# A change to a kernel

A Trainium2 kernel in raw Bass. Each change is traced through the code before it is run; then its result is given, and at the end why.

## The inputs

From the reference program:

~~~python
D_MODEL = 1024
BATCH = 1
SEQ = 512
DEPTH = 2
RET_HEADS = 4
RET_QK_DIM = D_MODEL // RET_HEADS
RET_V_DIM = 2 * RET_QK_DIM
RET_QK_W = RET_HEADS * RET_QK_DIM
RET_V_W = RET_HEADS * RET_V_DIM
RET_CHUNK = 128
ROPE_BASE = 10000.0
SB_HEADS = 16
SB_DIM = 64
SB_W = SB_HEADS * SB_DIM
SB_BLOCK = 128
D_FF = 4 * D_MODEL
N_MOD = 6
EPS = 1e-6
GN_EPS = 1e-5
IN_SPLITS = (RET_QK_W, RET_QK_W, RET_V_W, RET_V_W, SB_W, SB_W, SB_W, D_MODEL, D_MODEL)
IN_W = sum(IN_SPLITS)
kernel_name = "hybrid_retention_stickbreaking_gated_block"
_drawn_inputs = setup_inputs
def setup_inputs(seed: int = 0) -> dict:
    key = jax.random.key(seed)
    ks = jax.random.split(key, 16)
    f32 = jnp.float32
    def w(k, shape, fan_in):
        return jax.random.normal(k, shape, f32) * (fan_in ** -0.5)
    def gain(k, shape):
        return 1.0 + 0.02 * jax.random.normal(k, shape, f32)
    return {
        "x": jax.random.normal(ks[0], (BATCH, SEQ, D_MODEL), f32),
        "c": jax.random.normal(ks[1], (BATCH, D_MODEL), f32),
        "norm_mix_g": gain(ks[2], (DEPTH, D_MODEL)),
        "w_in": w(ks[3], (DEPTH, D_MODEL, IN_W), D_MODEL),
        "w_ret_out": w(ks[4], (DEPTH, RET_V_W, D_MODEL), RET_V_W),
        "w_sb_out": w(ks[5], (DEPTH, SB_W, D_MODEL), SB_W),
        "w_mix_out": w(ks[6], (DEPTH, D_MODEL, D_MODEL), D_MODEL),
        "norm_mlp_g": gain(ks[7], (DEPTH, D_MODEL)),
        "w_up": w(ks[8], (DEPTH, D_MODEL, D_FF), D_MODEL),
        "w_down": w(ks[9], (DEPTH, D_FF, D_MODEL), D_FF),
        "w_ada": w(ks[10], (DEPTH, D_MODEL, N_MOD * D_MODEL), D_MODEL),
        "b_ada": 0.02 * jax.random.normal(ks[11], (DEPTH, N_MOD * D_MODEL), f32),
        "final_g": gain(ks[12], (D_MODEL,)),
    }
def setup_inputs(seed=0):
    import zlib
    import numpy as np
    out = dict(_drawn_inputs(seed))
    spreads = {}
    factors = {'norm_mix_g': 3.283, 'norm_mlp_g': 2.876, 'final_g': 2.878}
    for name, (base, spread) in spreads.items():
        noise = np.random.default_rng([zlib.crc32(name.encode()), seed]).standard_normal(out[name].shape)
        drawn = base * np.exp(spread * noise) if base else spread * noise
        out[name] = __import__('jax').numpy.asarray(drawn.astype(out[name].dtype))
    for name, factor in factors.items():
        out[name] = (out[name] * factor).astype(out[name].dtype)
    return out
~~~

## The kernel

This version passes the check below. Parts that the changes do not touch are left out, as marked.

~~~python
import math
from contextlib import ExitStack
import numpy as np
import concourse.bass as bass
from concourse import mybir
P = 128
D = 1024
OUT_ORDER = [(t + 2 * pair, half) for pair in range(2) for half in range(2) for t in range(2)]
SEQ = 512
DEPTH = 2
KT = D // P
TB = SEQ // P
UNIT = 256
IN_W = 11264
RET_HEADS, RET_QK, RET_V = 4, 256, 512
SB_HEADS, SB_DIM = 16, 64
SB_GROUPS = SB_HEADS * SB_DIM // UNIT
# ... lines 18 to 24 left out
RET_LOOPS = RET_HEADS // 2
RET_PAIRS = 8
SB_FIRST = RET_LOOPS * RET_PAIRS * 2
SB_LOOP = SB_FIRST + 3
# ... lines 29 to 41 left out
ADA_BATCH = 4
# ... lines 43 to 49 left out
OFF = [0, 512, 1024, 896]
WID = [SEQ - P * j for j in range(TB)]
# ... lines 52 to 54 left out
HALVES = (slice(0, HALF), slice(HALF, SEQ))
NORM_STEPS = 2 * KT
BIG = 3.0e38
class Chain:
    def __init__(self, eng, sem):
        self.eng, self.sem, self.base, self.count = eng, sem, 0, 0
    def mark(self, ins):
        ins.then_inc(self.sem, 1)
        self.count += 1
    def settle(self):
        self.eng.wait_ge(self.sem, self.base + self.count)
    def link(self, ins):
        self.mark(ins)
        self.settle()
def hybrid_trunk(nc, x, c, norm_mix_g, w_in, w_ret_out, w_sb_out, w_mix_out, norm_mlp_g,
# ... lines 70 to 72 left out
    ds = bass.ds
    EXP_LN = "natural_log_exp_and_others"
    ctx = ExitStack()
    with ctx:
        def sb(name, shape, dt=f32):
            return ctx.enter_context(nc.sbuf_tensor(name, shape, dt))
        def sem(name):
            return ctx.enter_context(nc.semaphore(name))
        x_T = sb("x_T", [P, KT, SEQ])
        h_hi = sb("h_hi", [P, KT, SEQ], f32r)
        h_lo = sb("h_lo", [P, KT, SEQ], f32r)
        y_base = nc.sbuf_base
        y_hi = sb("y_hi", [P, KT, SEQ], f32r)
        y_lo = sb("y_lo", [P, KT, SEQ], f32r)
        first_y = nc.alloc_sbuf_tensor_at("first_y", [P, 2, KT, SEQ], f32, offset=y_base)
        ya = sb("ya", [P, KT, SEQ])
        w_raw = sb("w_raw", [P, 2, KT, UNIT])
        w_hi = sb("w_hi", [P, 4, KT, P], f32r)
        w_lo = sb("w_lo", [P, 4, KT, P], f32r)
        slab = sb("slab", [P, 4 * CAUSAL])
        WORK = 9216
# ... lines 94 to 99 stand in the diff
        upto = sb("upto", [P, P])
        before = sb("before", [P, P + 1])
        mod = sb("mod", [P, (DEPTH * MODS + 2) * KT])
        vecs = sb("vecs", [P, 6, KT])
        c_act = sb("c_act", [P, KT])
        one_c = sb("one_c", [P, 1])
        lane_c = sb("lane_c", [P, 1])
        n_scale = sb("n_scale", [P, 2 * DEPTH * KT])
        n_shift = sb("n_shift", [P, 2 * DEPTH * KT])
        eps_c = sb("eps_c", [P, 1])
        gn_eps_c = sb("gn_eps_c", [P, 1])
        def part(at, *shape):
            n = math.prod(shape)
            assert at + n <= WORK
            v = work[:, at:at + n]
            if len(shape) == 2:
                v = v.rearrange("p (a b) -> p a b", a=shape[0])
            if len(shape) == 3:
                v = v.rearrange("p (a b c) -> p a b c", a=shape[0], b=shape[1])
            return v
        row_sum = part(4096, 2, SEQ)
        c_lane = part(5120, KT, LANE)
        rows = part(8192, P)
        ada_raw = slab[:, 0:2 * KT * UNIT].rearrange("p (s k n) -> p s k n", s=2, k=KT)
        ada_sum = slab[:, 2 * KT * UNIT:(2 * KT + ADA_BATCH) * UNIT].rearrange("p (s n) -> p s n", s=ADA_BATCH)
        first_raw = (part(0, KT, SEQ), slab[:, 0:KT * SEQ].rearrange("p (k n) -> p k n", k=KT),
                     first_y[:, 0, :, :], first_y[:, 1, :, :])
        x_tok = ya[:, :, :].rearrange("p a b -> p (a b)").rearrange("p (t d) -> p t d", t=TB)
        qk = part(0, 4, SEQ)
        v_lo = y_lo[:, 4:8, :]
        g_ret = part(4096, TB, SEQ)
        p_ret = part(P_AT, CAUSAL)
        p_hi = y_hi[:, 4:8, :].rearrange("p a b -> p (a b)")[:, 0:CAUSAL]
        rope_t = part(8192, 2, SEQ)
        rot = part(7680, SEQ)
        gated_t = rot
        stats = sb("stats", [P, TB, 6])
        moments = sb("moments", [P, TB, 2])
# ... lines 138 to 145 stand in the diff
        gate_t = part(8704, SEQ)
        sg = part(0, KT, SEQ)
        merged_t = part(4096, 2, SEQ)
# ... lines 149 to 159 stand in the diff
        at_layer = (part(6144, 2, SEQ), part(7168, SEQ))
        at_mlp = (part(0, 2, SEQ), part(1024, SEQ))
        TAIL_BANKS = (4, 5)
        def rstd_of(t):
            return att[:, t, 0:HALF]
        def scaled(g):
            return att[:, 2 + g % 2, 0:HALF]
        def tail_late(j):
            return att[:, TAIL_BANKS[j], 0:HALF]
        def turned_out(t, half):
            return proj[:, half, :] if t == 0 else att[:, (2, 4, 0)[t - 1] + half, :]
# ... lines 171 to 173 left out
        ADA_BANK = RET_BANKS[2]
        def row_at(i):
            return OFF[TB - 1 - i]
        def row_wid(i):
            return P * (i + 1)
        def scores_of(a):
            return att_flat[:, 3 * a * SEQ:3 * a * SEQ + CAUSAL]
        rows_in, consts_in = sem("rows_in"), sem("consts_in")
        x_in, out_stored = sem("x_in"), sem("out_stored")
        first_in = [sem(f"first_in{i}") for i in range(FIRST_PAIRS)]
        ada_in = [sem("ada_in0"), sem("ada_in1")]
        ada_summed, ada_turned, ada_taken = sem("ada_summed"), sem("ada_turned"), sem("ada_taken")
        rows_done, rows_copied = sem("rows_done"), sem("rows_copied")
        first_turned, first_taken = sem("first_turned"), sem("first_taken")
        decay_in, rope_in = sem("decay_in"), sem("rope_in")
        raw_in = [sem("raw_in0"), sem("raw_in1")]
        consts_made, vecs_turned, vecs_ready = sem("consts_made"), sem("vecs_turned"), sem("vecs_ready")
        x_turned, x_ready, x_ready_dve = sem("x_turned"), sem("x_ready"), sem("x_ready_dve")
        c_sig, c_ready, c_spread, mods_ready = sem("c_sig"), sem("c_ready"), sem("c_spread"), sem("mods_ready")
        hi_ready, lo_ready = sem("hi_ready"), sem("lo_ready")
        proj_done = sem("proj_done")
        bank_free = [sem("bank_free0"), sem("bank_free1")]
        squared, sq_used, ms_done, rstd_ready = sem("squared"), sem("sq_used"), sem("ms_done"), sem("rstd_ready")
        x_normed, h_half, h_ready = sem("x_normed"), sem("h_half"), sem("h_ready")
        tail_done, tail_added = sem("tail_done"), sem("tail_added")
        qk_rotated = sem("qk_rotated")
        scores_done, probs_ready, ret_done = sem("scores_done"), sem("probs_ready"), sem("ret_done")
        v_half, probs_made, probs_half = sem("v_half"), sem("probs_made"), sem("probs_half")
        moments_ready, ret_rstd_ready, ret_normed = (
            sem("moments_ready"), sem("ret_rstd_ready"), sem("ret_normed"))
        ret_turned, ret_gated, sig_ready = sem("ret_turned"), sem("ret_gated"), sem("sig_ready")
# ... lines 205 to 211 stand in the diff
        y_turned, y_stored, y_stored_dve = (
            sem("y_turned"), sem("y_stored"), sem("y_stored_dve"))
        dve_own, act_own = sem("dve_own"), sem("act_own")
        def tiles(w):
            return w.rearrange("l (k p) n -> p l k n", p=P)
        win_v, wret_v, wsb_v, wmix_v, wup_v, wdown_v, wada_v = map(
            tiles, (w_in, w_ret_out, w_sb_out, w_mix_out, w_up, w_down, w_ada))
        block = ctx.enter_context(nc.Block())
        @block.sync
        def _(sp):
# ... lines 222 to 224 left out
            def load_ada(layer, i, k):
                if k < ADA_BATCH:
                    src = wada_v[:, ds(layer, 1), :, ds((ADA_FIRST + k) * UNIT + i * (ADA_LOOP * UNIT), UNIT)]
                else:
                    src = wada_v[:, ds((layer + i) % DEPTH, 1), :, ds((i + 1) % RET_LOOPS * (ADA_LOOP * UNIT) + (k - ADA_BATCH) * UNIT, UNIT)]
# ... lines 230 to 235 left out
            for i in range(FIRST_PAIRS):
                for part_of in range(2):
                    col = part_of * D + i * UNIT
                    sp.dma_start(first_raw[i][:, :, part_of * UNIT:(part_of + 1) * UNIT],
                                 wada_v[:, 0:1, :, col:col + UNIT].rearrange("p l k n -> p (l k) n")).then_inc(first_in[i], 16)
                if i == 0:
                    load(0, 0, win_v[:, 0:1, :, RQ:RQ + UNIT])
            load(0, 1, win_v[:, 0:1, :, RK:RK + UNIT])
            for layer in range(DEPTH):
                l1 = ds(layer, 1)
# ... lines 246 to 284 left out
            sp.wait_ge(out_stored, 16 * TB)
        @block.gpsimd
        def _(pool):
# ... lines 288 to 303 left out
            pool.sem_inc(lo_ready, LO_CREDIT)
            with pool.Fori(0, UNITS // 2) as v:
                for s in range(4):
                    pool.wait_ge(hi_ready, 4 * v + s + 1)
                    for part_of in range(4):
                        ks = slice(2 * part_of, 2 * part_of + 2)
                        ins = pool.tensor_tensor(w_lo[:, s, ks, :], w_raw[:, s // 2, ks, P * (s % 2):P * (s % 2 + 1)],
                                                 w_hi[:, s, ks, :], ALU.subtract)
                    ins.then_inc(lo_ready, 1)
        @block.scalar
        def _(act):
# ... lines 315 to 329 left out
            for k in range(KT):
                if k % 2:
                    act.wait_ge(x_turned, k + 1)
                    act.activation(x_T[:, k, :], att[:, k % 6, :], ACT.Copy).then_inc(x_ready, 1)
# ... lines 334 to 337 left out
            def split_weights(pair, unit, j, part_of=None):
                s = unit % 2
                if part_of != 1:
                    act.wait_ge(raw_in[s], 16 * (pair + unit // 2 + 1))
                ks = slice(0, KT) if part_of is None else slice(KT // 2 * part_of, KT // 2 * (part_of + 1))
                ins = act.activation(w_hi[:, 2 * s + j, ks, :], w_raw[:, s, ks, P * j:P * (j + 1)], ACT.Copy)
                if part_of != 0:
                    ins.then_inc(hi_ready, 1)
            def products(pair, unit, j):
                act.wait_ge(proj_done, 4 * pair + 2 * unit + j + 1)
            def added(pair, unit, half):
                act.wait_ge(bank_free[half], 2 * pair + unit + 2)
            def root(n, t):
# ... lines 351 to 353 left out
                act.activation(rstd, rstd, ACT.Exp, scale=-0.5).then_inc(rstd_ready, 1)
            def copy_rows(i):
                act.wait_ge(rows_done, i + 1)
                act.activation(row_sum[:, i % 2, :], att[:, 4 + i % 2, :], ACT.Copy).then_inc(rows_copied, 1)
            def first_root():
                act.wait_ge(ms_done, 2)
                own.link(act.activation(att[:, 0, :], att[:, 0, :], ACT.Ln, bias=eps_c[:, :]))
                act.activation(att[:, 0, :], att[:, 0, :], ACT.Exp, scale=-0.5).then_inc(rstd_ready, 2)
# ... lines 362 to 366 left out
            def high_half(n, g):
# ... lines 368 to 371 left out
                act.activation(h_hi[:, k, HALVES[t]], scaled(g), ACT.Identity,
                               bias=n_shift[:, ds(KT * n + k, 1)]).then_inc(h_half, 1)
# ... lines 374 to 395 left out
            def sigmoid(dst, src):
                ins = act.activation(dst, src, ACT.Sigmoid)
                act.preload_act_table_set(EXP_LN)
                return ins
            for layer in range(DEPTH):
# ... lines 401 to 414 left out
                for i in range(RET_LOOPS):
                    pair = first + RET_PAIRS * i
                    for j in range(2):
                        head = 4 * layer + 2 * i + j
                        u = 6 * j
                        for unit in (u, u + 1):
                            for half in range(2):
                                products(pair, unit, half)
                                if unit == u and half == 0:
                                    act.dma_start(decay_t[:, :], decay[:, ds(2 * i + j, 1), :].rearrange("p a n -> p (a n)")
                                                  ).then_inc(decay_in, 16)
                                split_weights(pair, unit + 2, half)
                        for unit in (u + 2, u + 3):
                            for half in range(2):
                                products(pair, unit, half)
                                col = UNIT * (unit - u - 2)
                                act.activation(v_hi[:, 2 * half:2 * half + 2, col:col + UNIT],
                                               proj[:, half, :].rearrange("p (a n) -> p a n", a=2),
                                               ACT.Copy).then_inc(v_half, 1)
                            for half in range(2):
                                split_weights(pair, unit + 2, half)
                        for n, j in enumerate((0, 1, 3, 2)):
                            act.wait_ge(probs_made, 4 * head + n + 1)
                            act.activation(p_hi[:, OFF[j]:OFF[j] + WID[j]], p_ret[:, OFF[j]:OFF[j] + WID[j]],
                                           ACT.Copy).then_inc(probs_half, 1)
                        for n in range(4):
                            if n == 2:
                                act.preload_act_table_set(EXP_LN)
                                act.wait_ge(moments_ready, head + 1)
                                own.link(act.activation(ret_rstd[:, :], moments[:, :, 1], ACT.Ln, bias=gn_eps_c[:, :],
                                                        scale=1.0 / RET_V))
                                act.activation(ret_rstd[:, :], ret_rstd[:, :], ACT.Exp,
                                               scale=-0.5).then_inc(ret_rstd_ready, 1)
                            unit, half = u + 4 + n // 2, n % 2
                            products(pair, unit, half)
                            act.activation(g_ret[:, n, :], proj[:, half, :], ACT.Sigmoid).then_inc(sig_ready, 1)
                            split_weights(pair, unit + 2, half)
                        act.preload_act_table_set(EXP_LN)
                    for unit in range(12, 16):
# ... lines 454 to 470 stand in the diff
                    products(pair, unit, half)
                    sigmoid(dst, proj[:, half, :]).then_inc(done, 1)
                    split_weights(pair, unit + 2, half)
                def logs(n):
                    for a in range(2):
                        act.wait_ge(z_done, 2 * n + a + 1)
                        own.link(act.activation(terms[:, a, :], scores_of(a), ACT.Abs))
                        own.link(act.activation(terms[:, a, :], terms[:, a, :], ACT.Exp, scale=-1.0))
                        act.activation(terms[:, a, :], terms[:, a, :], ACT.Ln, bias=1.0).then_inc(log_ready, 1)
                def weights(n, a):
                    act.wait_ge(logits_ready, 2 * n + a + 1)
                    act.activation(logits[:, a, :], logits[:, a, :], ACT.Exp).then_inc(weights_exp, 1)
                def head_pair_out(n, tile):
# ... lines 484 to 496 stand in the diff
                    for half in range(2):
                        act.wait_ge(gate_used, 8 * layer + 2 * g + half + 1)
                        products(pair, at, half)
                        act.activation(gate_t, proj[:, half, :], ACT.Sigmoid).then_inc(bank_free[half], 1)
                        if half == 0:
                            split_weights(pair, at + 2, 0)
                    act.preload_act_table_set(EXP_LN)
# ... lines 504 to 516 stand in the diff
                        split_weights(pair, at + 4, 0)
                        products(pair, at + 2, 1)
                        act.activation(sg[:, 3, :], proj[:, 1, :], ACT.Sigmoid).then_inc(bank_free[1], 1)
                        act.preload_act_table_set(EXP_LN)
                        weights(n + 1, 0)
                        split_weights(pair, at + 4, 1)
                        weights(n + 1, 1)
                        gate(pair, at + 3, 0, sg[:, 4, :], bank_free[0])
                        gate(pair, at + 3, 1, sg[:, 5, :], bank_free[1])
                    else:
                        store_v(pair, at + 2, 0)
                        weights(n + 1, 0)
                        store_v(pair, at + 2, 1)
                        for half in range(2):
                            split_weights(pair, at + 4, half)
                        weights(n + 1, 1)
                        for half in range(2):
                            store_q(pair, at + 3, half)
                    head_pair_out(n + 1, ds(2 * g + 1, 1))
                for g in range(SB_GROUPS - 1):
                    group(first + 2 * g, g, SB_LOOP, False)
                group(first, SB_GROUPS - 1, SB_LAST, True)
                for half in range(2):
                    gate(first, GB_LAST, half, sg[:, 6 + half, :], bank_free[half])
                for m in range(4):
                    for half in range(2):
                        act.wait_ge(merged_sum, KT * layer + 2 * m + half + 1)
                        act.activation(h_hi[:, 2 * m + half, :], merged_t[:, half, :], ACT.Copy).then_inc(merged_half, 1)
                        split_weights(first, SB_OUT + m + 2, half)
                for m in range(3):
                    for half in range(2):
                        products(first, MIX + m, half)
                        split_weights(first, MIX + m + 2, half)
# ... lines 550 to 554 left out
                def up(pair, f):
                    for m in range(4):
                        for half in range(2):
                            k = 2 * m + half
                            products(pair, MLP + m, half)
                            act.activation(relu_t[:, half, :], proj[:, half, :], ACT.Relu).then_inc(bank_free[half], 1)
                            act.wait_ge(u_ready, KT * (4 * layer + f) + k + 1)
                            act.activation(y_hi[:, k, :], u_t[:, half, :], ACT.Copy).then_inc(u_half, 1)
# ... lines 563 to 583 left out
            for n, (t, half) in enumerate(OUT_ORDER):
                if n % 2 == 1:
                    act.wait_ge(y_turned, n + 1)
                    act.activation(x_tok[:, t, SEQ * half:SEQ * (half + 1)], turned_out(t, half), ACT.Copy).then_inc(y_stored, 1)
        @block.tensor
        def _(pe):
# ... lines 590 to 625 left out
            def first_products(ks):
                for j in range(2):
                    if ks[0] == 0:
                        pe.wait_ge(lo_ready, j + 1 + LO_CREDIT)
                        pe.wait_ge(bank_free[j], 1)
# ... lines 631 to 664 left out
            def half_unit(pair, unit, j, hi, lo, tile_ready=None, between=None):
                slot = 2 * (unit % 2) + j
                pe.wait_ge(lo_ready, 4 * pair + 2 * unit + j + 1 + LO_CREDIT)
                pe.wait_ge(bank_free[j], 2 * pair + unit + 1)
# ... lines 669 to 680 left out
            def first_unit(pair, unit, hi, lo, tile_ready, steps):
                k0 = 0
                for step in steps:
                    for j in range(2):
                        slot = 2 * (unit % 2) + j
                        if k0 == 0:
                            pe.wait_ge(lo_ready, 4 * pair + 2 * unit + j + 1 + LO_CREDIT)
                            pe.wait_ge(bank_free[j], 2 * pair + unit + 1)
# ... lines 689 to 697 left out
            def token_unit(pair, unit):
                slot = 2 * (unit % 2)
                pe.wait_ge(lo_ready, 4 * pair + 2 * unit + 2 + LO_CREDIT)
                for t in range(TB):
                    if t % 2 == 0:
                        pe.wait_ge(bank_free[t // 2], 2 * pair + unit + 1)
# ... lines 704 to 716 left out
            def tail_unit(n, pair, unit, hi, lo, buffers):
                for t in range(2):
                    for j in range(2):
                        slot = 2 * (unit % 2) + j
                        if t == 0:
                            pe.wait_ge(lo_ready, 4 * pair + 2 * unit + j + 1 + LO_CREDIT)
                            pe.wait_ge(bank_free[j], 2 * pair + unit + 1)
                        dst = proj[:, j, HALVES[0]] if t == 0 else tail_late(j)
# ... lines 725 to 731 left out
            def normed_unit(n, pair, unit, buffers):
                for t in range(2):
                    k0 = 0
                    for step in (1, 1, 1, 1, 1, 1, 1, 1) if t == 0 else (1, 1, 1, 1, 4):
                        for j in range(2):
                            slot = 2 * (unit % 2) + j
                            if t == k0 == 0:
                                pe.wait_ge(lo_ready, 4 * pair + 2 * unit + j + 1 + LO_CREDIT)
                                pe.wait_ge(bank_free[j], 2 * pair + unit + 1)
# ... lines 741 to 751 left out
            for layer in range(DEPTH):
                first = layer * LAYER_PAIRS
                for i in range(RET_LOOPS):
                    pair = first + RET_PAIRS * i
                    for h in range(2):
# ... lines 757 to 767 left out
                        for j in range(TB):
                            for half in range(2):
                                last = pe.matmul(att_flat[:, OFF[j]:OFF[j] + WID[j]],
                                                 qk[:, 2 + half, P * j:P * (j + 1)], qk[:, half, P * j:SEQ],
# ... lines 772 to 777 left out
                        pe.wait_ge(bank_free[1], 2 * pair + u + 5)
                        for t in range(TB):
# ... lines 780 to 783 left out
                            for j in range(t + 1):
                                at = OFF[j] + P * (t - j)
                                for n, (p, v) in enumerate(((p_hi, v_hi), (p_hi, v_lo), (p_lo, v_hi))):
# ... lines 787 to 790 left out
                        pe.wait_ge(ret_normed, 4 * head + TB)
                        for e in range(4):
                            for t in range(TB):
                                last = pe.transpose(att[:, TURNED_BANKS[e], P * t:P * (t + 1)],
                                                    qk[:, t, P * e:P * (e + 1)], ident[:, :])
                            last.then_inc(ret_turned, 1)
                        half_unit(pair, u + 5, 1, h_hi, h_lo)
                    def gated_ready(k):
                        pe.wait_ge(ret_gated, 4 * (4 * layer + 2 * i) + k + 1)
                    first_unit(pair, 12, y_hi, y_lo, gated_ready, (4, 4))
                    for m in range(1, 4):
# ... lines 802 to 820 stand in the diff
                        for i in range(j, TB):
                            at = 3 * a * SEQ + OFF[j] + P * (i - j)
                            last = pe.transpose(att_flat[:, at:at + P],
                                                logits[:, a, row_at(i) + P * j:row_at(i) + P * (j + 1)], ident[:, :])
                    last.then_inc(weights_turned, 1)
                def outputs(n, tile):
                    pe.wait_ge(weights_ready, 2 * n + 2)
                    for j in range(TB):
# ... lines 829 to 835 stand in the diff
                whole_unit(first, SB_FIRST, h_hi, h_lo)
                token_unit(first, SB_FIRST + 1)
# ... lines 838 to 852 stand in the diff
                        token_unit(pair, at + 2)
                    half_unit(pair, at + 3, 0, h_hi, h_lo)
                    turn_weights(n + 1, 0)
                    half_unit(pair, at + 3, 1, h_hi, h_lo, between=lambda: turn_weights(n + 1, 1))
                    outputs(n + 1, 1)
                for g in range(SB_GROUPS - 1):
                    group(first + 2 * g, g, SB_LOOP, False)
                group(first, SB_GROUPS - 1, SB_LAST, True)
# ... lines 861 to 884 left out
            for i, (t, half) in enumerate(OUT_ORDER):
# ... lines 886 to 895 left out
        def _(dve):
# ... lines 897 to 900 left out
            for s in range(2):
                dve.sem_inc(bank_free[s], 1)
            dve.sem_inc(gate_used, 1)
            dve.sem_inc(sb_ready, 1)
# ... lines 905 to 911 left out
            dve.tensor_tensor(c_act[:, :], c_act[:, :], vecs[:, 0, :], ALU.mult).then_inc(c_ready, 1)
# ... lines 913 to 928 left out
            def weigh_rows(acc, raw, done):
                own.link(dve.tensor_scalar(acc, raw[:, 0, :], c_act[:, 0:1], None, ALU.mult))
                for k in range(1, KT):
                    ins = dve.scalar_tensor_tensor(acc, raw[:, k, :], c_act[:, k:k + 1], acc, ALU.mult, ALU.add)
                    if k < KT - 1:
                        own.link(ins)
                    else:
                        ins.then_inc(done, 1)
# ... lines 937 to 943 left out
            def take_first(i):
                dve.wait_ge(first_turned, i + 1)
                cols = slice(2 * i, 2 * i + 2)
                scale = mod[:, KT + 2 * i:KT + 2 * i + 2]
# ... lines 948 to 951 left out
            def first_scale(k):
# ... lines 953 to 956 left out
                dve.scalar_tensor_tensor(att[:, 2 + k % 2, :], x_T[:, k, :], n_scale[:, k:k + 1], att[:, 0, :],
                                         ALU.mult, ALU.mult).then_inc(x_normed, 2)
            def first_low(k):
                dve.wait_ge(h_half, 2 * (k + 1))
                dve.scalar_tensor_tensor(h_lo[:, k, :], att[:, 2 + k % 2, :], n_shift[:, k:k + 1], h_hi[:, k, :],
                                         ALU.add, ALU.subtract).then_inc(h_ready, 2)
# ... lines 963 to 971 left out
            def scale_and_shift(layer, which):
# ... lines 973 to 977 left out
                dve.tensor_copy(n_shift[:, ds(KT * n, KT)], mod[:, ds(shift, KT)]).then_inc(mods_ready, 1)
# ... lines 979 to 981 left out
            def take_ada(layer, i, batch):
# ... lines 983 to 985 left out
                ins = dve.tensor_tensor(mod[:, at], mod[:, at], att[:, ADA_BANK, 0:2 * ADA_BATCH], ALU.add)
                ins.then_inc(ada_taken, 1)
                dve.wait_ge(ada_taken, 6 * layer + 3 * i + batch + 1)
            def products(pair, unit, half):
                dve.wait_ge(proj_done, 4 * pair + 2 * unit + half + 1)
            def taken(pair, unit, half):
                dve.wait_ge(bank_free[half], 2 * pair + unit + 2)
            def free(ins, half):
                ins.then_inc(bank_free[half], 1)
# ... lines 995 to 998 left out
            def add_tail(n, j, t, pair, unit, gate_col):
# ... lines 1000 to 1003 left out
                else:
                    products(pair, unit, j)
                    dve.scalar_tensor_tensor(x, tail_late(j), gate, x, ALU.mult, ALU.add).then_inc(tail_added, 1)
            def scale_step(n, g):
# ... lines 1008 to 1012 left out
                dve.scalar_tensor_tensor(scaled(g), x_T[:, k, HALVES[t]], n_scale[:, ds(KT * n + k, 1)],
                                         rstd_of(t), ALU.mult, ALU.mult).then_inc(x_normed, 1)
            def low_step(n, g):
                k, t = g % KT, g // KT
                dve.wait_ge(h_half, NORM_STEPS * n + g + 1)
                dve.scalar_tensor_tensor(h_lo[:, k, HALVES[t]], scaled(g), n_shift[:, ds(KT * n + k, 1)],
                                         h_hi[:, k, HALVES[t]], ALU.add, ALU.subtract).then_inc(h_ready, 1)
# ... lines 1020 to 1028 left out
            def norm_tail(n, pair, unit, gate_col, buffers, last=False):
# ... lines 1030 to 1038 left out
                else:
                    for g in range(NORM_STEPS):
# ... lines 1041 to 1043 left out
                        dve.scalar_tensor_tensor(y_T[:, k, HALVES[t]], x_T[:, k, HALVES[t]], vecs[:, 5, k:k + 1],
                                                 rstd_of(t), ALU.mult, ALU.mult).then_inc(x_normed, 1)
                        if g in between:
                            between[g]()
            for layer in range(DEPTH):
                first = layer * LAYER_PAIRS
                dve.sem_inc(ada_summed, ADA_CREDIT)
                for i in range(RET_LOOPS):
                    pair = first + RET_PAIRS * i
                    for h in range(2):
                        head = 4 * layer + 2 * i + h
                        u = 6 * h
                        def low_v(n):
                            half, col = n % 2, UNIT * (n // 2)
# ... lines 1058 to 1062 left out
                        for n in range(2):
# ... lines 1064 to 1071 left out
                            dve.wait_ge(bank_free[1], 2 * pair + u + n + 2)
# ... lines 1073 to 1080 left out
                        for j in (0, 1, 3, 2):
                            dve.tensor_tensor(p_ret[:, OFF[j]:OFF[j] + WID[j]], att_flat[:, OFF[j]:OFF[j] + WID[j]],
                                              decay_t[:, 0:WID[j]], ALU.mult).then_inc(probs_made, 1)
                        for n, j in enumerate((0, 1, 3, 2)):
                            dve.wait_ge(probs_half, 4 * head + n + 1)
                            ins = dve.tensor_tensor(p_lo[:, OFF[j]:OFF[j] + WID[j]], p_ret[:, OFF[j]:OFF[j] + WID[j]],
                                                    p_hi[:, OFF[j]:OFF[j] + WID[j]], ALU.subtract)
                        ins.then_inc(probs_ready, 1)
# ... lines 1089 to 1112 left out
                        for t in range(TB):
                            dve.tensor_scalar(qk[:, t, :], att[:, RET_BANKS[t], :], moments[:, t, 0:1],
                                              ret_rstd[:, t:t + 1], ALU.subtract, ALU.mult).then_inc(ret_normed, 1)
                        silu(2)
                        taken(pair, u + 5, 0)
                        for e in range(4):
                            if e == 3:
                                silu(3)
                                taken(pair, u + 5, 1)
                            dve.wait_ge(ret_turned, 4 * head + e + 1)
                            own.link(dve.tensor_tensor(gated_t, g_ret[:, e, :], att[:, TURNED_BANKS[e], :], ALU.mult))
                            own.link(dve.tensor_copy(y_hi[:, 4 * h + e, :], gated_t))
                            dve.tensor_tensor(y_lo[:, 4 * h + e, :], gated_t, y_hi[:, 4 * h + e, :],
                                              ALU.subtract).then_inc(ret_gated, 1)
                            dve.wait_ge(ret_gated, 4 * head + e + 1)
                    for m in range(4):
                        for half in range(2):
                            products(pair, 12 + m, half)
                            k = 2 * m + half
                            free(dve.tensor_tensor(ya[:, k, :], ya[:, k, :], proj[:, half, :], ALU.add), half)
# ... lines 1133 to 1136 left out
                def make_tables():
                    own.mark(dve.memset(causal_t, BIG))
                    own.link(dve.memset(carry_t, 1.0))
                    for i in range(TB):
                        own.mark(dve.tensor_copy(causal_t[:, OFF[i]:OFF[i] + P], upto[:, :]))
                        diag = row_at(i) + P * i
                        edge = 0 if i == 0 else 1
                        own.mark(dve.tensor_copy(carry_t[:, diag - edge:diag + P], before[:, 1 - edge:]))
                    own.settle()
                def log_weights(n, a):
                    dve.wait_ge(log_ready, 2 * n + a + 1)
                    own.link(dve.scalar_tensor_tensor(terms[:, a, :], scores_of(a), 0.0, terms[:, a, :],
                                                      ALU.max, ALU.add))
                    own.link(dve.tensor_tensor_scan(logits[:, a, ::-1], carry_t[:, ::-1], terms[:, a, ::-1],
# ... lines 1151 to 1179 stand in the diff
                        log_weights(n, half)
# ... lines 1181 to 1193 stand in the diff
                for g in range(SB_GROUPS - 1):
                    group(first + 2 * g, g, SB_LOOP, False)
                group(first, SB_GROUPS - 1, SB_LAST, True)
                gates = MODS * KT * layer
                for m in range(7):
                    for half in range(2):
                        k = 2 * (m % 4) + half
                        if m < 4:
                            products(first, SB_OUT + m, half)
                            free(dve.tensor_tensor(merged_t[:, half, :], proj[:, half, :], sg[:, k, :], ALU.mult), half)
                            taken(first, SB_OUT + m, half)
# ... lines 1205 to 1207 left out
                            dve.tensor_tensor(h_lo[:, k, :], merged_t[:, half, :], h_hi[:, k, :],
                                              ALU.subtract).then_inc(merged_ready, 1)
# ... lines 1210 to 1213 left out
                def quarter(pair, f, last):
                    for m in range(4):
                        for half in range(2):
# ... lines 1217 to 1220 left out
                            taken(pair, MLP + m, half)
                            dve.tensor_tensor(u_t[:, half, :], relu_t[:, half, :], relu_t[:, half, :],
                                              ALU.mult).then_inc(u_ready, 1)
                            dve.wait_ge(u_half, n + 1)
                            dve.tensor_tensor(y_lo[:, k, :], u_t[:, half, :], y_hi[:, k, :],
                                              ALU.subtract).then_inc(u_split, 1)
# ... lines 1227 to 1237 left out
            for n, (t, half) in enumerate(OUT_ORDER):
                if n % 2 == 0:
                    dve.wait_ge(y_turned, n + 1)
                    dve.tensor_copy(x_tok[:, t, SEQ * half:SEQ * (half + 1)], turned_out(t, half)).then_inc(y_stored_dve, 1)
def rope_tables():
    half = RET_QK // 2
# ... lines 1244 to 1266 left out
~~~

## The check

Each version is built for the chip and then run in the instruction-level simulator with its race detector on. The run must end, and the outputs must be finite and agree with the reference within bounds. A version can fail by a data race, a semaphore race, a deadlock, NaN or inf, wrong values, a read of memory that it has not written, or a refusal by the build. The simulator fills memory that was never written with NaN and refuses most reads of bytes that still belong to an earlier tile.

## Change 1, to the kernel above

~~~diff
--- before.py
+++ after.py
@@ -94,6 +94,9 @@
         work_base = nc.sbuf_base
         work = sb("work", [P, WORK])
         v_hi = nc.alloc_sbuf_tensor_at("v_hi", [P, TB, RET_V], f32r, offset=work_base + 4 * V_AT)
+        k_hi, k_lo, q_hi, q_lo = (
+            nc.alloc_sbuf_tensor_at(name, [P, 2, SEQ], f32r, offset=work_base + 4 * (1024 + 1024 * i))
+            for i, name in enumerate(("k_hi", "k_lo", "q_hi", "q_lo")))
         p_lo = nc.alloc_sbuf_tensor_at("p_lo", [P, CAUSAL], f32r, offset=work_base + 4 * P_AT)
         ident = sb("ident", [P, P])
         ones = sb("ones", [P, P])
@@ -138,8 +141,7 @@
         mean_diff = sb("mean_diff", [P, TB])
         ret_rstd = sb("ret_rstd", [P, TB])
         decay_t = sb("decay_t", [P, SEQ])
-        sb_next = part(0, 3, 1024)
-        sb_now = part(3072, 3, 1024)
+        v_next, v_sb = (part(at, TB, UNIT) for at in (0, 5120))
         terms = part(6144, 2, CAUSAL)
         causal_t, carry_t = slab[:, 0:CAUSAL], slab[:, CAUSAL:2 * CAUSAL]
         logits = slab[:, 2 * CAUSAL:4 * CAUSAL].rearrange("p (a n) -> p a n", a=2)
@@ -149,11 +151,6 @@
         relu_t = part(0, 2, SEQ)
         u_t = part(1024, 2, SEQ)
         y_T = part(2048, KT, SEQ)
-        now_k, now_v, now_q = 0, 1, 2
-        def tile2(buf, i):
-            return buf[:, i, :].rearrange("p (a t) -> p a t", a=2)
-        def blocks(buf, i):
-            return buf[:, i, :].rearrange("p (s d) -> p s d", s=TB)
         proj = ctx.enter_context(nc.psum_tensor("proj", [P, 2, SEQ], f32))
         att = ctx.enter_context(nc.psum_tensor("att", [P, 6, SEQ], f32))
         att_flat = att[:, :, :].rearrange("p b n -> p (b n)")
@@ -205,7 +202,7 @@
         z_done, log_ready, logits_ready = sem("z_done"), sem("log_ready"), sem("logits_ready")
         weights_exp, weights_turned, weights_ready = sem("weights_exp"), sem("weights_turned"), sem("weights_ready")
         sb_done, sb_half, sb_ready = sem("sb_done"), sem("sb_half"), sem("sb_ready")
-        qk_now, v_now = sem("qk_now"), sem("v_now")
+        k_half, q_half, v_now = sem("k_half"), sem("q_half"), sem("v_now")
         gate_used, merged_sum, merged_half, merged_ready = (
             sem("gate_used"), sem("merged_sum"), sem("merged_half"), sem("merged_ready"))
         u_ready, u_half, u_split = sem("u_ready"), sem("u_half"), sem("u_split")
@@ -454,17 +451,17 @@
                         for half in range(2):
                             products(pair, unit, half)
                             split_weights(pair, unit + 2, half)
-                def store_feature(pair, unit, half, dst, scale=1.0):
+                def store_k(pair, unit, half):
                     products(pair, unit, half)
-                    act.activation(dst, proj[:, half, :], ACT.Copy, scale=scale).then_inc(bank_free[half], 1)
+                    act.activation(k_hi[:, half, :], proj[:, half, :], ACT.Copy).then_inc(k_half, 1)
+                def store_q(pair, unit, half):
+                    products(pair, unit, half)
+                    act.activation(q_hi[:, half, :], proj[:, half, :], ACT.Copy,
+                                   scale=SB_DIM ** -0.5).then_inc(q_half, 1)
                     split_weights(pair, unit + 2, half)
-                def store_k(pair, unit, half, to=sb_next):
-                    store_feature(pair, unit, half, tile2(to, now_k)[:, half, :])
-                def store_q(pair, unit, half, to=sb_next):
-                    store_feature(pair, unit, half, tile2(to, now_q)[:, half, :], SB_DIM ** -0.5)
-                def store_v(pair, unit, half, to=sb_next):
+                def store_v(pair, unit, half, to=v_next):
                     products(pair, unit, half)
-                    act.activation(blocks(to, now_v)[:, 2 * half:2 * half + 2, :],
+                    act.activation(to[:, 2 * half:2 * half + 2, :],
                                    proj[:, half, :].rearrange("p (a n) -> p a n", a=2),
                                    ACT.Copy).then_inc(bank_free[half], 1)
                 def gate(pair, unit, half, dst, done):
@@ -484,13 +481,14 @@
                     act.wait_ge(sb_done, n + 1)
                     act.activation(y_hi[:, tile, :], att[:, SB_OUT_BANK:SB_OUT_BANK + 1, :], ACT.Copy).then_inc(sb_half, 1)
                 for half in range(2):
-                    store_k(first, SB_FIRST, half, sb_now)
+                    store_k(first, SB_FIRST, half)
+                    split_weights(first, SB_FIRST + 2, half)
                 for half in range(2):
-                    store_v(first, SB_FIRST + 1, half, sb_now)
+                    store_v(first, SB_FIRST + 1, half, v_sb)
                 for half in range(2):
                     split_weights(first, SB_FIRST + 3, half)
                 for half in range(2):
-                    store_q(first, SB_FIRST + 2, half, sb_now)
+                    store_q(first, SB_FIRST + 2, half)
                 def group(pair, g, at, last):
                     n = 8 * layer + 2 * g
                     logs(n)
@@ -504,13 +502,19 @@
                     weights(n, 0)
                     split_weights(pair, at + 2, 1)
                     weights(n, 1)
-                    for half in range(2):
-                        if last:
+                    if last:
+                        for half in range(2):
                             gate(pair, at + 1, half, sg[:, half, :], bank_free[half])
-                        else:
-                            store_k(pair, at + 1, half)
-                    head_pair_out(n, ds(2 * g, 1))
-                    logs(n + 1)
+                        head_pair_out(n, ds(2 * g, 1))
+                        logs(n + 1)
+                    else:
+                        store_k(pair, at + 1, 0)
+                        split_weights(pair, at + 3, 0)
+                        head_pair_out(n, ds(2 * g, 1))
+                        act.wait_ge(z_done, 2 * (n + 1) + 2)
+                        store_k(pair, at + 1, 1)
+                        logs(n + 1)
+                        split_weights(pair, at + 3, 1)
                     if last:
                         products(pair, at + 2, 0)
                         act.activation(sg[:, 2, :], proj[:, 0, :], ACT.Sigmoid).then_inc(bank_free[0], 1)
@@ -802,19 +806,21 @@
                         whole_unit(pair, 12 + m, y_hi, y_lo)
                     if has_ada(layer, i, 2):
                         turn_ada(layer, i, 2)
-                def scores(n, tile):
+                def scores(n, g, tile):
+                    q_pair, q_unit = (first + 2 * (g - 1), SB_LOOP + 3) if g else (first, SB_FIRST + 2)
+                    pe.wait_ge(bank_free[tile], 2 * q_pair + q_unit + 2)
                     for i in (3, 2, 1, 0):
                         if i == 1:
                             pe.wait_ge(sb_ready, n + 1)
-                        for a in range(2):
-                            r = slice(SB_DIM * a, SB_DIM * (a + 1))
-                            at = 3 * a * SEQ + row_at(i)
-                            last = pe.matmul(att_flat[:, at:at + row_wid(i)],
-                                             tile2(sb_now, now_q)[r, tile, P * i:P * (i + 1)],
-                                             tile2(sb_now, now_k)[r, tile, 0:row_wid(i)],
-                                             start=i > 0, stop=True, skip_group_check=True)
-                            if i == 0:
-                                last.then_inc(z_done, 1)
+                        for m, (q, k) in enumerate(((q_hi, k_hi), (q_hi, k_lo), (q_lo, k_hi))):
+                            for a in range(2):
+                                r = slice(SB_DIM * a, SB_DIM * (a + 1))
+                                at = 3 * a * SEQ + row_at(i)
+                                last = pe.matmul(att_flat[:, at:at + row_wid(i)],
+                                                 q[r, tile, P * i:P * (i + 1)], k[r, tile, 0:row_wid(i)],
+                                                 start=i > 0 and m == 0, stop=True, skip_group_check=True)
+                                if i == 0 and m == 2:
+                                    last.then_inc(z_done, 1)
                 def turn_weights(n, a):
                     pe.wait_ge(weights_exp, 2 * n + a + 1)
                     for j in range(TB):
@@ -829,7 +835,7 @@
                         for a in range(2):
                             col = 2 * SB_DIM * tile + SB_DIM * a
                             last = pe.matmul(att[SB_DIM * a:SB_DIM * (a + 1), SB_OUT_BANK, P * j:SEQ],
-                                             blocks(sb_now, now_v)[:, j, col:col + SB_DIM],
+                                             v_sb[:, j, col:col + SB_DIM],
                                              terms[:, a, OFF[j]:OFF[j] + WID[j]],
                                              start=j == 0, stop=j == TB - 1, skip_group_check=True)
                     last.then_inc(sb_done, 1)
@@ -838,15 +844,14 @@
                 whole_unit(first, SB_FIRST + 2, h_hi, h_lo)
                 def group(pair, g, at, last):
                     n = 8 * layer + 2 * g
-                    pe.wait_ge(qk_now, SB_GROUPS * layer + g + 1)
-                    scores(n, 0)
+                    scores(n, g, 0)
                     whole_unit(pair, at, h_hi, h_lo)
                     half_unit(pair, at + 1, 0, h_hi, h_lo)
                     turn_weights(n, 0)
                     half_unit(pair, at + 1, 1, h_hi, h_lo, between=lambda: turn_weights(n, 1))
                     pe.wait_ge(v_now, SB_GROUPS * layer + g + 1)
                     outputs(n, 0)
-                    scores(n + 1, 1)
+                    scores(n + 1, g, 1)
                     if last:
                         whole_unit(pair, at + 2, h_hi, h_lo)
                     else:
@@ -1151,29 +1156,32 @@
                                                     0.0, ALU.mult, ALU.add))
                     dve.tensor_tensor(logits[:, a, :], scores_of(a), logits[:, a, :],
                                       ALU.subtract).then_inc(logits_ready, 1)
-                def mask_weights(n):
-                    for a in range(2):
-                        dve.wait_ge(weights_turned, 2 * n + a + 1)
-                        dve.tensor_tensor(terms[:, a, :], scores_of(a), causal_t, ALU.min).then_inc(weights_ready, 1)
+                def mask_weights(n, a):
+                    dve.wait_ge(weights_turned, 2 * n + a + 1)
+                    dve.tensor_tensor(terms[:, a, :], scores_of(a), causal_t, ALU.min).then_inc(weights_ready, 1)
                 def low_output(n, tile):
                     dve.wait_ge(sb_half, n + 1)
                     dve.tensor_tensor(y_lo[:, tile, :], att[:, SB_OUT_BANK:SB_OUT_BANK + 1, :], y_hi[:, tile, :],
                                       ALU.subtract).then_inc(sb_ready, 1)
-                def take_qk(pair, unit):
-                    taken(pair, unit, 1)
-                    for part_of in (now_k, now_q):
-                        ins = dve.tensor_copy(sb_now[:, part_of, :], sb_next[:, part_of, :])
-                    ins.then_inc(qk_now, 1)
+                def low_k(n):
+                    dve.wait_ge(k_half, n + 1)
+                    free(dve.tensor_tensor(k_lo[:, n % 2, :], proj[:, n % 2, :], k_hi[:, n % 2, :],
+                                           ALU.subtract), n % 2)
+                def low_q(n):
+                    dve.wait_ge(q_half, n + 1)
+                    free(dve.scalar_tensor_tensor(q_lo[:, n % 2, :], proj[:, n % 2, :], SB_DIM ** -0.5,
+                                                  q_hi[:, n % 2, :], ALU.mult, ALU.subtract), n % 2)
                 def take_v():
-                    dve.tensor_copy(sb_now[:, now_v, :], sb_next[:, now_v, :]).then_inc(v_now, 1)
+                    dve.tensor_copy(v_sb, v_next).then_inc(v_now, 1)
                 scale_and_shift(layer, 1)
                 if layer < DEPTH - 1:
                     scale_and_shift(layer + 1, 0)
                 for half in range(2):
-                    taken(first, SB_FIRST + 2, half)
-                dve.sem_inc(qk_now, 1)
+                    low_k(8 * layer + half)
                 dve.sem_inc(v_now, 1)
                 make_tables()
+                for half in range(2):
+                    low_q(8 * layer + half)
                 def group(pair, g, at, last):
                     n = 8 * layer + 2 * g
                     for half in range(2):
@@ -1181,13 +1189,21 @@
                         taken(pair, at, half)
                         dve.tensor_tensor(ya[:, ds(2 * g + half, 1), :], ya[:, ds(2 * g + half, 1), :],
                                           gate_t.rearrange("p (a n) -> p a n", a=1), ALU.mult).then_inc(gate_used, 1)
-                    mask_weights(n)
+                    mask_weights(n, 0)
+                    if not last:
+                        low_k(n + 2)
+                    mask_weights(n, 1)
                     low_output(n, ds(2 * g, 1))
+                    if not last:
+                        low_k(n + 3)
                     for a in range(2):
                         log_weights(n + 1, a)
-                    mask_weights(n + 1)
+                    mask_weights(n + 1, 0)
                     if not last:
-                        take_qk(pair, at + 3)
+                        low_q(n + 2)
+                    mask_weights(n + 1, 1)
+                    if not last:
+                        low_q(n + 3)
                     low_output(n + 1, ds(2 * g + 1, 1))
                     if not last:
                         take_v()
~~~

### Trace

1. Hunks in order.
- New f32r tensors `k_hi, k_lo, q_hi, q_lo`, [P,2,512], at `work` elements 1024, 2048, 3072, 4096.
- `sb_next`/`sb_now` give way to `v_next` (0..1023) and `v_sb` (5120..6143); `tile2`, `blocks` go.
- `qk_now` is replaced by `k_half`, `q_half`.
- ACT: `store_k`/`store_q` write the hi tensors and increment `k_half`/`q_half`; `store_v` writes `to` directly; the prologue and `group` are reordered, with a new `z_done` wait.
- PE: `scores` waits on `bank_free[tile]`, runs three f32r products; `outputs` reads `v_sb`.
- DVE: `mask_weights` per `a`; `low_k`/`low_q` free the banks; `take_qk` goes; `take_v` copies `v_next` to `v_sb`.

2. Layout. v_next 0..1023, k_hi 1024..2047, k_lo 2048..3071, q_hi 3072..4095, q_lo 4096..5119, v_sb 5120..6143, `terms` from 6144: disjoint, no SBUF growth. `V_AT` and `P_AT` are left out.

3. Counts. SB_FIRST=32, SB_LOOP=35, SB_GROUPS=4. `k_half`: 2 in the prologue plus 2 for each of g=0,1,2 gives 8 per layer; `low_k(8*layer+half)`, `low_k(n+2)`, `low_k(n+3)` wait 1..8 at layer 0 and 9..16 at layer 1. `q_half` is the same. Each K and Q half frees its bank once, now from DVE. In `scores`, g=0 waits `2*first+36`, the value `taken(first, 34)` uses. For g=1, unit 38 of pair `first`: `2*first+40`. For g=3, pair `first+4`: `2*first+48`, which is `at+3` of group 2. PE's products for the following unit are issued after `scores(n,g,0)`, so `bank_free[0]` cannot pass that value early; `low_q` follows `low_k` on DVE's FIFO queue and waits `q_half`. For tile 1 the value was already waited by `half_unit(pair, at, 1)` (`2*pair+at+1`). The first read of all four tensors follows their writes.

4. `bank_free` order. Unit 32 freed by `low_k`, 33 by `store_v`, 34 by `low_q`; each free needs products that PE issued after waiting on the previous free (`half_unit`, `token_unit`). Increments stay in one sequence.

5. K overwrite. `store_k(pair,at+1,0)` overwrites `k_hi[:,0]`, read by `scores(n)`: `logs(n)` waited `z_done` 2n+2 earlier on ACT. Both `z_done` increments sit on the last two matmuls (i=0, m=2), and the Trainium skill's TensorE page states that matmuls complete in program order. `k_hi[:,1]` is read by `scores(n+1)`: `act.wait_ge(z_done, 2*(n+1)+2)` precedes the write. `k_lo` writes follow `k_half`. Q writes come after `logs(n+1)`. All closed.

6. Deadlock, group 0. PE `scores(1)` needs `outputs(0)` (DVE `mask_weights(0,1)`, after `low_k(2)`, needing `store_k(…,0)`, needing products of 36 half 0, issued before `turn_weights(0,0)`) and `sb_ready` 2 (`low_output(0)`, needing `head_pair_out(0)`, now placed before ACT's `z_done` wait). `low_k(3)` needs `store_k(…,1)`, which follows `z_done` 4; `low_output(0)` stands ahead of it on DVE. `token_unit(37)` needs `hi_ready` for unit 37 (split earlier) and both banks of 36. `half_unit(38,0)` needs `split_weights(38,0)`, done before; `half_unit(38,1)` needs `split_weights(38,1)`, after `logs(1)`. `low_q(2)` needs `store_q`, after `weights(1,1)`, which needs only `log_weights`. No cycle is found.

7. Order of splits: 37/0, 37/1, 38/0, 38/1, 39, 40. `hi_ready` stays in sequence. Is `split_weights(38,1)` safe over slot 1, held by unit 36 half 1? `store_k(…,1)` waited `products(36,1)`. Slot 0 likewise by `products(36,0)`.

8. Accumulation. Offsets by i: 896 (width 128), 1024 (256), 512 (384), 0 (512). i=3 in bank 0, i=2 in bank 1, i=1 in bank 2, i=0 in bank 1 columns 896..1023. m=0 starts for i>0; m=1,2 add. For i=0, m=0 has no start: i=2's start cleared bank 1's bits and set only 512..895, so it overwrites, and m=1,2 add. The values are right. a=0 uses banks 0–2, a=1 banks 3–5, so the two row tiles use different banks.

9. Removed `take_qk` carried `taken(pair, at+3, 1)`, which ordered `take_v` after ACT's `store_v`. Now: `store_v(at+2)` precedes `store_q` on ACT's FIFO queue, and DVE's `low_q(n+3)` waits `q_half`. `v_sb` overwrite against `outputs(n+1)`: `low_output(n+1)` waits `sb_half`, behind `sb_done`. Next `store_v` over `v_next` against `take_v`: PE waits `v_now` before `token_unit(at+2)`, whose products ACT waits for. These hold.

10. Removed prologue `taken(first, 34, half)` before `sem_inc(v_now)` and `make_tables`. `v_now` now rises before `store_v(…, v_sb)` completes; PE's `scores(n,0,0)` waits `bank_free[0]` 36, and `whole_unit(35)` waits both banks, all behind `store_v`. Can `v_now` race? At layer 1 the `sem_inc` to 5 is a sequencer act following `low_k` waits on `k_half`, which lie behind all layer-0 PE waits. `make_tables` writes `slab` 0..2559, shared with `ada_raw`; it now follows `k_half` for unit 32 instead of unit 34. PE's `turn_ada(layer,i,2)` precedes unit 32, and DVE's `weigh_rows` reads come earlier on the same queue with `take_ada` waits; those call sites are left out. No fault follows from the printed lines.

11. First writes over retention buffers. `k_hi` overlaps `qk` (0..2047), last read by PE transposes before unit 32's products. `q_hi`, `k_lo` cover 2048..4095; `q_lo` covers `g_ret` 0..1, read on DVE before waits on `ret_gated`. These regions were written in the same phase before, under `work`, through the same products wait.

12. Last group. `sg[:,k]` covers 512k..512k+511. `gate` writes `sg[:,0..1]` (0..1023, `v_next`), last read by `take_v` of g=2; products of `at+1` half 0 are issued before PE's `v_now` wait. Is the read ordered? ACT's `weights(n,0)` waited `logits_ready`, raised by DVE's `log_weights(n)`, later than `take_v` on the FIFO queue with intervening linked ops. Closed by that wait. `sg[:,2]` = `k_hi[:,0]`, `sg[:,3]` = `k_hi[:,1]`, `sg[:,4..5]` = `k_lo`, `sg[:,6..7]` = `q_hi`: all written after `logs(n+1)`, hence after `z_done` for the last scores. `merged_t` (4096..5119) = `q_lo`, written after `products(first, SB_OUT+m)`. No read of K or Q follows those writes within the layer.

13. Operands. f32r outputs from ACT Copy and DVE subtract, with one PSUM input each; all start at partition 0. The new matmuls take both operands f32r from 64 partitions starting at 0 or 64, widths 128–512, into 128 output partitions; operand start partitions agree. The Trainium skill notes that float32r matmuls force the full column group, which a 128-column output meets; on f32r with row tile 64 it does not say. `low_k` reads `proj` after ACT's read finishes (`k_half`), so no bank is shared at once.

14. Precision. Hi/lo with three products drops only lo·lo; scaling by 0.125 is exact.

15. Weighing. No count mismatch, cycle or unordered pair emerges. The riskiest new access is ACT's write of `k_hi[:,1]` against `scores(n+1)`, closed by `act.wait_ge(z_done, 2*(n+1)+2)`. Residual risk lies in the f32r row-tiled matmul at build and the earlier `make_tables`. The version is expected to pass.

Verdict before the run: it passes the check (chance of passing: 66 in 100).

### Result

The version passed the check. It also gave the right result on a Trainium2 chip.

## Why change 1 passed

A near version failed with a data race:

~~~text
RaceCondition: Single-core race (core 0)
READ(q_lo_54) without proper synchronization with prior op WRITE(q_lo_54) which is DVE instruction #500, but this READ is only synchronized with DVE instructions through #499.
Prior Instruction I-16744 : DVE TensorScalarPtr wait:S[q_half]>=1 out=[dt.float32r@q_lo_54_set:[[1024, 128], [1, 512]]] in=[dt.float32@proj_set:[[1024, 128], [1, 512]], 0.125, dt.float32r@q_hi_53_set:[[1024, 128], [1, 512]]] op0=AluOpType.mult reverse0=False op1=AluOpType.subtract reverse1=False apply_transpose=False is_tensor_scalar_addr=False is_scalar_tensor_tensor=True is_tensor_tensor_scan=False negate_second_output=False  update:S[bank_free0]++1
[cut]
~~~

From that version to this one (the hunks that bear on the fault; 3 others are left out):

~~~diff
--- before.py
+++ after.py
@@ -808,7 +807,7 @@
                     if has_ada(layer, i, 2):
                         turn_ada(layer, i, 2)
-                def scores(n, tile):
-                    pe.wait_ge(k_split, n + 1)
-                    pe.wait_ge(q_split, n + 1)
+                def scores(n, g, tile):
+                    q_pair, q_unit = (first + 2 * (g - 1), SB_LOOP + 3) if g else (first, SB_FIRST + 2)
+                    pe.wait_ge(bank_free[tile], 2 * q_pair + q_unit + 2)
                     for i in (3, 2, 1, 0):
                         if i == 1:
@@ -1169,10 +1168,8 @@
                     free(dve.tensor_tensor(k_lo[:, n % 2, :], proj[:, n % 2, :], k_hi[:, n % 2, :],
                                            ALU.subtract), n % 2)
-                    dve.sem_inc(k_split, 1)
                 def low_q(n):
                     dve.wait_ge(q_half, n + 1)
                     free(dve.scalar_tensor_tensor(q_lo[:, n % 2, :], proj[:, n % 2, :], SB_DIM ** -0.5,
                                                   q_hi[:, n % 2, :], ALU.mult, ALU.subtract), n % 2)
-                    dve.sem_inc(q_split, 1)
                 def take_v():
                     dve.tensor_copy(v_sb, v_next).then_inc(v_now, 1)
~~~

The exposed place is PE's read of `q_lo` in `scores`, which DVE writes in `low_q`. The guarding line is `pe.wait_ge(bank_free[tile], 2 * q_pair + q_unit + 2)`. `free` attaches that increment to the writing instruction through `ins.then_inc(bank_free[half], 1)`. For layer 0, group 0, the value is 36: one initial credit plus units 0 to 34, the last freed by `low_q` itself. `low_k` for the same half freed unit 32 earlier in that count.

The near version waited instead on `q_split`, raised by a standalone `dve.sem_inc(q_split, 1)` after the subtract. The message shows the write I-16744, DVE instruction #500, carrying only `update:S[bank_free0]++1`, and a read of `q_lo` synchronized only through #499. The reading instruction is cut from the message; it is likely the `(q_lo, k_hi)` matmul in `scores`.

The rule comes from the Trainium skill, "PSUM — Partial Sum Buffer": an increment signals completion when attached to the producing engine instruction (or to a drain), not when it stands alone behind it, since the sequencer runs ahead once earlier work is dispatched. That page's example uses a nop; the message agrees for `sem_inc`. The near version on a chip: not run.

The trace in hindsight. The forecast was right. Step 3 decided it: it recounted the `bank_free` values (36, 40, 48 plus `2*first`) and tied them to `low_q`, though it never stated that the wait holds because the increment rides on the write. Step 8 is right: `row_at(i)` is `OFF[3-i]`, so i=3 sits at 0 (bank 0), i=2 at 512 (bank 1), i=1 at 1024 (bank 2), i=0 at 896 (bank 1), as its offsets and banks say. Step 11 is false in "through the same products wait": before the change, 1024..3071 belonged to `sb_next` and were first written in group 0, behind the products of units 37 and 38, while `k_hi` and `k_lo` are now written there from unit 32 on, and `k_lo` and `q_lo` by DVE behind `k_half` and `q_half`. The outcome did not depend on it. Steps 10 and 11 rested on left-out lines. The chip result settles the f32r row-tile doubt.

To carry over. When a change adds a cross-engine wait for freshly written data, check that the semaphore waited on is incremented by `then_inc` on the writing instruction (or on a later compute instruction of the same engine, as with `lo_ready` and `probs_ready` here, or on a drain, or by another engine that has itself waited for the write, as DVE's `low_q` waits `q_half` for ACT's write of `q_hi`), not by a standalone `sem_inc` placed after it with no wait or drain between.
